# A change to a kernel

A Trainium2 kernel in raw Bass. Each change is traced through the code before it is run; then its result is given, and at the end why.

## The inputs

From the reference program:

~~~python
D_MODEL = 1024
BATCH = 1
SEQ = 256
DEPTH = 1
DEC_BATCH = 8
DEC_SEQ = 8
PAST_LEN = 2048
PAGE_SIZE = 128
D_MIX = D_MODEL
CONV_W = D_MIX // 2
CONV_GROUPS = 8
CONV_K = 3
LRU_W = D_MIX - CONV_W
LRU_HEADS = 8
LRU_HEAD_DIM = LRU_W // LRU_HEADS
LRU_CONV_K = 4
LRU_C = 8.0
N_EXPERTS = 32
TOP_K = 4
D_FF = D_MODEL
SWIGLU_LIMIT = 7.0
SWIGLU_ALPHA = 1.702
MOE_BLOCK = 128
LN_EPS = 1e-5
RMS_EPS = 1e-6
DEEPNORM_ALPHA = (2.0 * DEPTH) ** 0.25
DEEPNORM_BETA = (8.0 * DEPTH) ** -0.25
IN_COLS = 3 * CONV_W + 2 * LRU_W
kernel_name = "hybrid_conv_rglru_moe_decoder_step"
~~~

The reference program's inputs, by name, type and shape:

~~~text
x_prompt: float32 [1, 256, 1024]
x_sample: float32 [8, 8, 1024]
state_conv_a: float32 [1, 8, 2, 512]
state_conv_b: float32 [1, 8, 3, 512]
state_lru_h: float32 [1, 8, 512]
w_in: float32 [1, 1024, 2560]
conv_a_w: float32 [1, 3, 512]
conv_b_w: float32 [1, 4, 512]
conv_b_b: float32 [1, 512]
lru_wa: float32 [1, 8, 64, 64]
lru_ba: float32 [1, 512]
lru_wi: float32 [1, 8, 64, 64]
lru_bi: float32 [1, 512]
lru_lambda: float32 [1, 512]
gn_a: float32 [1, 512]
gn_b: float32 [1, 512]
w_out: float32 [1, 1024, 1024]
ln1_g: float32 [1, 1024]
ln1_b: float32 [1, 1024]
router_w: float32 [1, 1024, 32]
router_b: float32 [1, 32]
exp_w_gate: float32 [1, 32, 1024, 1024]
exp_b_gate: float32 [1, 32, 1024]
exp_w_up: float32 [1, 32, 1024, 1024]
exp_b_up: float32 [1, 32, 1024]
exp_w_down: float32 [1, 32, 1024, 1024]
exp_b_down: float32 [1, 32, 1024]
ln2_g: float32 [1, 1024]
ln2_b: float32 [1, 1024]
~~~

## The kernel

This version passes the check below. Parts that the changes do not touch are left out, as marked.

~~~python
import itertools
import math
from contextlib import ExitStack
import concourse.bass as bass
from concourse import mybir
P = 128
D = 1024
CH = D // P
SEQ = 256
NB, DS = 8, 8
T = SEQ + NB * DS
TILES = [(0, 128), (128, 128), (256, 64)]
# ... lines 13 to 19 left out
NE, TOPK = 32, 4
UT = 64
MAXU = NE + T * TOPK // UT
TABW = MAXU + 2
HALF = D // 2
SLOTW = 4 * D
NSLOT = 6
# ... lines 27 to 30 left out
X1_SHARES = (1, 2, 1)
# ... lines 32 to 45 left out
NORM_ORDER = (0, 2, 1)
GI = 4 + 128
BIAS_AFTER = 20
# ... lines 49 to 55 stand in the diff
    ALU, ACT, AX = mybir.AluOpType, mybir.ActivationFunctionType, mybir.AxisListType
    with ExitStack() as ctx:
        def sb(name, shape, dt=fp32):
            return ctx.enter_context(nc.sbuf_tensor(name, shape, dt))
# ... lines 60 to 64 left out
        ln_g = late_pad[:, 3 * D:4 * D]
        xT = sb("xT", [P, CH, T])
        ident = sb("ident", [P, P])
        ones = sb("ones", [P, P])
        ones_bf = sb("ones_bf", [P, P], bf16)
# ... lines 70 to 83 left out
        unit_steps = sb("unit_steps", [P, T // UT - 1])
# ... lines 85 to 88 left out
        ln_b = sb("ln_b", [P, D])
        stats = sb("stats", [P, 3, 12])
        mean_var = sb("mean_var", [P, 3, 2])
        rstd = sb("rstd", [P, 3])
        shift = sb("shift", [P, 3])
        unit_expert = sb("unit_expert", [1, TABW], i32)
        units_through = sb("units_through", [1, NE], i32)
# ... lines 96 to 99 left out
        def carve(parts, *dims):
            n = math.prod(dims)
            v = area[0:parts, at[0]:at[0] + n]
            at[0] += n
            assert at[0] <= AREA, at[0]
            return v if len(dims) == 1 else v.rearrange("p (a b) -> p a b", b=dims[1])
# ... lines 106 to 110 left out
        mult = carve(P, CT, OW)
# ... lines 112 to 135 left out
        down_bias = ln_b[:, 0:HALF]
# ... lines 137 to 141 left out
        top_v = carve(P, 3, 8)
        exps = carve(P, 3, NE)
        gsum = carve(P, 6)
# ... lines 145 to 155 left out
        start_of = carve(P, NE)
        pos = carve(P, 3, NE)
        first_member = carve(P, 3, UT)
        ended = carve(P, NE)
# ... lines 160 to 165 stand in the diff
        rests = [unit_area[:, 0:D], unit_area[:, D:2 * D]]
        xT_flat = xT[:, :, :].rearrange("p c t -> p (c t)")
        mixT_flat = mixT[:, :, :].rearrange("p c t -> p (c t)")
        x_parts = [xT_flat[:, k * HALF:(k + 1) * HALF].bitcast(bf16) for k in range(5)] + \
            [mixT_flat[:, k * HALF:(k + 1) * HALF].bitcast(bf16) for k in range(3)]
        x_rows = mixT_flat[:, 3 * HALF:4 * HALF]
        xTu = mixT_flat[:, 4 * HALF:5 * HALF]
# ... lines 173 to 178 stand in the diff
        S = {n: sem(n) for n in (
            "params_in gatew_in router_in ln1_in ln2_in "
            "ident_ok four_ok consts_ok pads_ok input_bias_ok hist_ok "
            "xt_psum xt_dve xt_act chan_psum chan_ok lam_dve lam_act lam_ok "
            "proj_done xl_ok gl_ok c_ok bank_dve plain_ok xc_ok gates_psum sig_ok gelu_in gelu_t ath_ok one_m mult_ok "
# ... lines 184 to 190 stand in the diff
            "gate_done gate_free up_done up_free sig_done glu_ok hid_ok banks_open "
            "member_ok gathered rows_ok xu_psum xu_ok hu_psum hu_ok y_done y_ok "
# ... lines 193 to 196 left out
        x_in, x1_ok, ln2_ok = ([sem(f"{n}{t}") for t in range(3)] for n in ("x_in", "x1_ok", "ln2_ok"))
        arrived = [sem(f"arrived{c}") for c in range(CH)]
        piece_in = {3: {0: arrived[0], 3: arrived[1]}, 5: {0: arrived[2], 3: arrived[3]}}
        first_pieces_in = [arrived[4], arrived[5]]
# ... lines 201 to 205 left out
        experts = [a["exp_w_gate"][0], a["exp_w_up"][0], a["exp_w_down"][0]]
# ... lines 207 to 216 left out
        def logits(t):
            return bank[LOGIT_BANKS[t]][:, 0:NE + 8 - TOPK]
# ... lines 219 to 225 left out
        def _(sp):
# ... lines 227 to 249 left out
                sp.dma_start(ring[:, s, :], slot_src(s, 0)).then_inc(slot_loaded[s], 16)
            sp.dma_start(router_w[:, :, :], a["router_w"][0].rearrange("(c p) e -> p c e", p=P))\
# ... lines 252 to 257 stand in the diff
            for i, (g, s) in enumerate(IN_GROUPS[3:]):
                sp.wait_ge(S["proj_done"], CT * (i + 1))
# ... lines 260 to 276 left out
            sp.wait_ge(S["states_sb"], 1)
            for name, col, n in (("prompt_conv_a", OUT_PA, 2), ("prompt_conv_b", OUT_PB, 3),
                                 ("prompt_lru_h", OUT_PH, 1),
                                 ("sample_conv_a", OUT_SA, 16), ("sample_conv_b", OUT_SB, 24),
                                 ("sample_lru_h", OUT_SH, 8)):
                dst = a[name][0]
# ... lines 283 to 294 stand in the diff
                else:
                    sp.wait_ge(slot_loaded[0], e * 16 + 16)
# ... lines 297 to 304 stand in the diff
                for _, c, end in pieces:
                    i = FIRST_PIECES.index((s, c, end))
                    sp.wait_ge(S["chunks_used"], used * len(FIRST_PIECES) + i)
                    sp.sem_inc(S["sp_step"], 1)
                    sp.dma_start(ring[:, s, c * D:end * D], slot_src(s, 1)[:, c * D:end * D])\
                        .then_inc(first_pieces_in[s], 16)
# ... lines 311 to 322 stand in the diff
            with sp.Fori(3, LOOP_END, len(pads)) as e:
                for k in range(len(pads)):
                    expert = sp.value_load(expert_at[0:1, bass.ds(e + k, 1)], min_val=0, max_val=NE - 1)
# ... lines 326 to 331 left out
            for e, s in itertools.product((NE - 2, NE - 1), range(NSLOT)):
                if s == 0:
                    used = sp.value_load(units_through[0:1, e - 1:e], min_val=1, max_val=MAXU)
                sp.wait_ge(freed[s], used)
# ... lines 336 to 354 left out
            for t, (t0, n) in enumerate(TILES):
                for h_ in range(2):
                    cols = slice(h_ * HALF, (h_ + 1) * HALF)
# ... lines 358 to 365 left out
        def _(pool):
            g = nc.gpsimd
            step = [0]
            def settle(ins):
                step[0] += 1
                ins.then_inc(S["pool_step"], 1)
                pool.wait_ge(S["pool_step"], step[0])
# ... lines 373 to 389 left out
            g.tensor_scalar(unit_steps[:, :], iota_i[:, 1:T // UT], UT, None, ALU.mult).then_inc(S["consts_ok"], 1)
# ... lines 391 to 426 left out
            put(OUT_PA, 2, cv_pad[:, :, S0 - 2:S0])
            for j in range(CT):
# ... lines 429 to 446 stand in the diff
                used = pool.value_load(units_through[0:1, before], min_val=1, max_val=MAXU)
                freed = (half_used[0], S["gate_done"], half_used[1], S["up_done"], half_used[2], S["y_done"])
                for s in slots:
                    pool.wait_ge(pad_loaded[s], (e - (s < DIRECT)) * 16)
                    pool.wait_ge(freed[s], used)
                    pool.sem_inc(S["pool_step"], 1)
                    if s > slots[0] or s == 0:
                        before_it = (s - 1) % NSLOT
                        pool.wait_ge(slot_loaded[before_it], (e - (s == 0)) * 16 + 16 * (PRIOR[before_it] + 1))
# ... lines 456 to 458 left out
                    g.tensor_copy(ring[:, s, 3 * D:], src(s)[:, 3 * D:]).then_inc(slot_loaded[s], 16)
# ... lines 460 to 467 left out
            for t in range(2):
                for h_ in range(2):
                    cols = slice(h_ * HALF, (h_ + 1) * HALF)
# ... lines 471 to 474 left out
        def _(act):
            s_ = nc.scalar
            step = [0]
            def settle(ins):
                step[0] += 1
                ins.then_inc(S["act_step"], 1)
                act.wait_ge(S["act_step"], step[0])
# ... lines 482 to 514 left out
            def gate_sigmoids(j):
# ... lines 516 to 518 left out
                for odd in range(2):
                    src = slice(64 * (1 - odd), 64 * (1 - odd) + 64)
                    last = s_.activation(drive[64 * odd:64 * odd + 64, j, :], bank[5][src, 0:OW], ACT.Sigmoid,
                                         bias=input_bias[src, j, odd:odd + 1])
                last.then_inc(S["sig_ok"], 1)
            for j in range(CT):
                act.wait_ge(S["proj_done"], 2 * CT + j + 1)
                s_.copy(gate_c[:, j, :], bank[j][:, 0:T]).then_inc(S["c_ok"], 1)
                gate_sigmoids(j)
            act.wait_ge(S["gelu_in"], 1)
            s_.activation(tmp[:, :, 0:T], tmp[:, :, 0:T], ACT.Tanh, scale=GELU_B).then_inc(S["gelu_t"], 1)
# ... lines 530 to 553 left out
            s_.activation(tmp[:, :, 0:T], plain_a[:, :, 0:T], ACT.Square).then_inc(S["squared"], 1)
# ... lines 555 to 557 left out
            def states_copied():
                act.wait_ge(S["states_psum"], 1)
                s_.copy(states_out, bank[2][0:OUTS, :]).then_inc(S["states_sb"], 1)
            def x1t(t, h_, count):
                act.wait_ge(S["x1t_psum"], count)
                s_.copy(xT[:, 4 * h_:4 * h_ + 4, t * P:(t + 1) * P],
                        bank[((2, 3), (4, 5))[t][h_]][:, :].rearrange("p (c n) -> p c n", c=4))\
                    .then_inc(S["x1t_act"], 1)
            def logit_parts(t):
                n = TILES[t][1]
                act.wait_ge(S["part_psum"], NORM_ORDER.index(t) + 1)
                s_.copy(logit_part[:, t, 0:n], bank[LOGIT_BANKS[t]][:, 0:n]).then_inc(S["part_ok"], 1)
            def root(t):
                n = TILES[t][1]
                act.wait_ge(S["var_ok"], NORM_ORDER.index(t) + 1)
                s_.activation(rstd[0:n, t:t + 1], rstd[0:n, t:t + 1], ACT.Sqrt).then_inc(S["rstd_ok"], 1)
            def normed(t, cols):
                n = TILES[t][1]
                act.wait_ge(S["shift_ok"], NORM_ORDER.index(t) + 1)
                s_.activation(x[0:n, t, cols], x[0:n, t, cols], ACT.Identity, bias=shift[0:n, t:t + 1],
                              scale=rstd[0:n, t:t + 1]).then_inc(S["norm_ok"], 1)
            root(0)
            root(2)
            x1t(0, 0, 1)
            x1t(0, 1, 1)
# ... lines 583 to 588 stand in the diff
            root(1)
# ... lines 590 to 598 stand in the diff
            def high_part(t):
                n = TILES[t][1]
                act.wait_ge(x1_ok[t], X1_SHARES[t])
# ... lines 602 to 611 stand in the diff
                act.wait_ge(S["rest_ok"], t + 1)
                s_.copy(x_parts[3 * t + 1], rests[t]).then_inc(S["mid_ok"], 1)
            act.wait_ge(S["rest_ok"], 3)
            s_.copy(x_parts[7][0:UT, :], rests[0][0:UT]).then_inc(S["mid_ok"], 1)
            s_.copy(x_parts[6][UT:P, :], rests[0][0:UT]).then_inc(S["mid_ok"], 1)
            act.wait_ge(S["banks_open"], 1)
            for t in range(2):
                for h_ in range(2):
                    s_.mul(sum_bank(t, h_), x[:, t, h_ * HALF:(h_ + 1) * HALF], ALPHA).then_inc(S["seeded"], 1)
            act.wait_ge(S["gates_T_psum"], 1)
            for g in range(4):
                rows = slice(g * NE, (g + 1) * NE)
                t = g // 2
                if t == 0:
# ... lines 626 to 632 stand in the diff
                s_.activation(sig, bank[0][:, :], ACT.Sigmoid, scale=SWISH).then_inc(S["sig_done"], 1)
                if more_to_come:
                    act.wait_ge(S["gathered"], u + 2)
                    s_.copy(x_rows, bank[3][:, :]).then_inc(S["rows_ok"], 1)
# ... lines 637 to 643 stand in the diff
                        bank[0][:, 0:3 * GI - UT]).then_inc(S["spread_ok"], 1)
                act.wait_ge(S["y_done"], u + 1)
                act.wait_ge(S["gate_slot_ok"], u + 1)
                if not more_to_come:
                    s_.mul(y_last, bank[1][:, :], gate_slot[:, 0:1]).then_inc(S["y_ok"], 1)
                    return
                s_.mul(y_parts[0], bank[1][:, :], gate_slot[:, 0:1]).then_inc(S["y_hi_ok"], 1)
                act.wait_ge(S["y_rest_ok"], u + 1)
                s_.copy(y_parts[1], bank[1][:, :]).then_inc(S["y_mid_ok"], 1)
# ... lines 653 to 655 left out
            for t in range(2):
                act.wait_ge(S["ln2_var"], t + 1)
                s_.activation(rstd[:, t:t + 1], rstd[:, t:t + 1], ACT.Sqrt).then_inc(S["ln2_rstd"], 1)
                act.wait_ge(S["ln2_rstd"], t + 1)
                for h_ in range(2):
                    cols = slice(h_ * HALF, (h_ + 1) * HALF)
                    act.wait_ge(S["ln2_centred"], 2 * t + h_ + 1)
                    s_.mul(result[:, t, cols], result[:, t, cols], rstd[:, t:t + 1]).then_inc(S["ln2_scaled"], 1)
            act.wait_ge(S["ln2_var"], 3)
            for rows in (slice(UT, P), slice(0, UT)):
                s_.activation(rstd[rows, 2:3], rstd[0:UT, 2:3], ACT.Sqrt).then_inc(S["ln2_rstd"], 1)
        @block.vector
        def _(dve):
            v = nc.vector
            step = [0]
            def settle(ins):
                step[0] += 1
                ins.then_inc(S["dve_step"], 1)
                dve.wait_ge(S["dve_step"], step[0])
# ... lines 675 to 697 left out
            v.tensor_scalar(w, q, 1.0, None, ALU.add).then_inc(S["lam_dve"], 1)
# ... lines 699 to 729 left out
            v.tensor_tensor(bias_parts[0:NE], bias_raw[0:NE], bias_parts[0:NE], ALU.subtract)\
                .then_inc(S["bias_split"], 1)
            v.tensor_copy(bias_sel[:, :], four_ident[0:3 * NE, 0:1].to_broadcast([3 * NE, UT])).then_inc(S["sel_ok"], 1)
            arg = tmp[:, :, 0:T]
            dve.wait_ge(S["gl_ok"], CT)
# ... lines 735 to 741 stand in the diff
                    last = v.tensor_tensor(dst[:, part, :], router_w[:, part, :],
                                           chan[:, :, row + h_].unsqueeze(2).to_broadcast([P, 4, NE]), ALU.mult)
            settle(last)
            v.reduce_sum(const_part[:, 0:NE], gained_w.rearrange("p c e -> p e c"), AX.X)
# ... lines 746 to 758 left out
            v.scalar_tensor_tensor(mult, tmp, 1.0, mult, ALU.add, ALU.mult).then_inc(S["one_m"], 1)
# ... lines 760 to 770 left out
            v.tensor_tensor_scan(h, decay.rearrange("p c w -> p (c w)"), drive.rearrange("p c w -> p (c w)"),
                                 0.0, ALU.mult, ALU.add).then_inc(S["h_ok"], 1)
# ... lines 773 to 784 left out
            v.reduce_sum(sq_sum[:, 0, :], sq.rearrange("p c t -> p t c"), AX.X).then_inc(S["sqb_ok"], 1)
# ... lines 786 to 823 left out
            v.reduce_sum(sq_sum[:, 1, :], sq.rearrange("p c t -> p t c"), AX.X).then_inc(S["sqa_ok"], 1)
# ... lines 825 to 845 left out
            def inverse_variance(t, n, s):
                settle(v.bn_aggr(mean_var[0:n, t, :], stats[0:n, t, :].rearrange("p (a b) -> p a b", b=6)))
                settle(v.tensor_scalar(rstd[0:n, t:t + 1], mean_var[0:n, t, 1:2], LN_EPS, None, ALU.add))
                v.reciprocal(rstd[0:n, t:t + 1], rstd[0:n, t:t + 1]).then_inc(S[s], 1)
            def base_logits(t):
                n, i = TILES[t][1], NORM_ORDER.index(t)
                dve.wait_ge(S["rstd_ok"], i + 1)
                v.tensor_scalar(shift[0:n, t:t + 1], mean_var[0:n, t, 0:1], rstd[0:n, t:t + 1], -1.0,
                                ALU.mult, ALU.mult).then_inc(S["shift_ok"], 1)
                dve.wait_ge(S["shift_ok"], i + 1)
                settle(v.scalar_tensor_tensor(logit_base[0:n, t, :], bank[7][0:n, CONST_COL:CONST_COL + NE],
                                              shift[0:n, t:t + 1], logit_offset[0:n], ALU.mult, ALU.add))
            def affine(t, cols):
                settle(v.scalar_tensor_tensor(x[:, t, cols], x[:, t, cols], mean_var[:, t, 0:1], ln_g[:, cols],
                                              ALU.subtract, ALU.mult))
                v.scalar_tensor_tensor(x[:, t, cols], x[:, t, cols], rstd[:, t:t + 1], ln_b[:, cols],
                                       ALU.mult, ALU.add).then_inc(x1_ok[t], 1)
            dve.wait_ge(S["ln1_in"], 32)
            def residual(t):
                n, i = TILES[t][1], NORM_ORDER.index(t)
                dve.wait_ge(S["out_psum"], i + 1)
                dve.wait_ge(S["lru_left"], 3)
# ... lines 868 to 870 left out
            def half_residual(t, h_, done):
                cols = slice(h_ * HALF, (h_ + 1) * HALF)
                dve.wait_ge(S["out_psum"], done)
                v.scalar_tensor_tensor(x[:, t, cols], bank[CONV_BANKS[t][h_]][:, :], rms[:, 3 + t:4 + t], x[:, t, cols],
# ... lines 875 to 922 stand in the diff
                    last = v.tensor_scalar(member[:, t, :], iota_s[:, :], unit_base[:, u], where(t),
                                           ALU.add, ALU.is_equal)
                last.then_inc(S["member_ok"], 1)
            dve.wait_ge(S["rank_psum"], 4)
# ... lines 927 to 936 left out
            v.reduce_sum(expert_col, ended, AX.X).then_inc(S["expert_col_ok"], 1)
# ... lines 938 to 957 left out
            dve.wait_ge(S["expert_psum"], 1)
            v.tensor_scalar(unit_expert[:, :], bank[1][0:1, 0:TABW], float(NE - 1), None, ALU.min)\
                .then_inc(S["tab_ok"], 1)
            dve.wait_ge(S["exp_ok"], 3)
# ... lines 962 to 967 left out
            settle(v.tensor_tensor(gate_rest, gate_of, gate_parts[:, :, :, 0], ALU.subtract))
            settle(v.tensor_copy(gate_parts[:, :, :, 1], gate_rest))
# ... lines 970 to 977 stand in the diff
                v.tensor_tensor(rests[t], x[:, t, :], x_parts[3 * t], ALU.subtract).then_inc(S["rest_ok"], 1)
            dve.wait_ge(S["rest_ok"], 2)
            dve.wait_ge(S["mid_ok"], 1)
            v.tensor_tensor(x_parts[2], rests[0], x_parts[1], ALU.subtract).then_inc(S["parts_ok"], 1)
# ... lines 982 to 987 left out
            v.tensor_tensor(x_parts[5], rests[1], x_parts[4], ALU.subtract).then_inc(S["parts_ok"], 1)
# ... lines 989 to 997 left out
            def unit(u, then=None):
                dve.wait_ge(S["gate_done"], u + 1)
                v.tensor_scalar(bank[0][:, :], bank[0][:, :], LIMIT, None, ALU.min).then_inc(S["gate_free"], 1)
                if then:
                    next_expert, next_unit = then
                    dve.wait_ge(S["gated_ok"], u + 1)
                    members(lambda t: place[:, t, next_expert], next_unit)
                dve.wait_ge(S["sig_done"], u + 1)
                v.tensor_tensor(hid, bank[0][:, :], sig, ALU.mult).then_inc(S["glu_ok"], 1)
                dve.wait_ge(S["up_done"], u + 1)
                v.tensor_scalar(bank[1][:, :], bank[1][:, :], LIMIT, -LIMIT, ALU.min, ALU.max)\
                    .then_inc(S["up_free"], 1)
                dve.wait_ge(S["up_free"], u + 1)
                dve.wait_ge(S["glu_ok"], u + 1)
                v.scalar_tensor_tensor(hid, bank[1][:, :], 1.0, hid, ALU.add, ALU.mult).then_inc(S["hid_ok"], 1)
                dve.wait_ge(S["spread_ok"], u + 1)
                if not then:
                    for t in range(3):
                        last = v.reduce_sum(gate_part[:, t:t + 1], spread_last[:, t * GI:t * GI + 4], AX.X)
                    settle(last)
                    v.reduce_sum(gate_slot[:, :], gate_part[:, :], AX.X).then_inc(S["gate_slot_ok"], 1)
                else:
                    v.reduce_sum(gate_slot[:, :], spread[:, :, 0:4], AX.XY).then_inc(S["gate_slot_ok"], 1)
                    dve.wait_ge(S["gu_bias_used"], u + 1)
                    v.tensor_copy(bias_sel[:, :], four_ident[0:3 * NE, next_expert].to_broadcast([3 * NE, UT]))\
                        .then_inc(S["sel_ok"], 1)
                    dve.wait_ge(S["member_ok"], u + 4)
                    gated_members(member, next_expert)
                    dve.wait_ge(S["y_hi_ok"], u + 1)
                    v.scalar_tensor_tensor(bank[1][:, :], bank[1][:, :], gate_slot[:, 0:1], y_parts[0],
                                           ALU.mult, ALU.subtract).then_inc(S["y_rest_ok"], 1)
                    dve.wait_ge(S["y_mid_ok"], u + 1)
                    v.tensor_tensor(y_parts[2], bank[1][:, :], y_parts[1], ALU.subtract).then_inc(S["y_ok"], 1)
# ... lines 1031 to 1036 left out
            for t in range(2):
# ... lines 1038 to 1040 left out
                for h_ in range(2):
                    cols = slice(h_ * HALF, (h_ + 1) * HALF)
# ... lines 1043 to 1059 left out
        def _(pe):
            mm = nc.tensor.matmul
# ... lines 1062 to 1174 left out
            def x1t(t, chunks, done):
# ... lines 1176 to 1181 left out
                last.then_inc(S["x1t_psum"], 1)
            def router(t, chunks, copied):
                t0, n = TILES[t]
                pe.wait_ge(S["x1t_act"], copied)
# ... lines 1186 to 1190 left out
            def logit_sum(t):
                n = TILES[t][1]
                pe.wait_ge(S["part_ok"], NORM_ORDER.index(t) + 1)
                mm(bank[LOGIT_BANKS[t]][0:n, 0:NE], logit_part[:, t, 0:n], four_ident[:, :], start=True, stop=True)\
                    .then_inc(S["logit_psum"], 1)
            def stay_warm(n, b=6):
                for _ in range(n):
                    mm(bank[b][:, 0:CH * NE], ident[:, :], router_w[:, :, :].rearrange("p c e -> p (c e)"),
                       start=True, stop=True)
            whole, lower, upper = range(CH), range(4), range(4, CH)
# ... lines 1201 to 1206 left out
            router(0, whole, 2).then_inc(S["part_psum"], 1)
            x1t(1, upper, 4)
            logit_sum(0)
            router(2, whole, 3).then_inc(S["part_psum"], 1)
            router(1, lower, 4)
            router(1, upper, 5).then_inc(S["part_psum"], 1)
            logit_sum(2)
            logit_sum(1)
            states_rows()
# ... lines 1216 to 1249 stand in the diff
            members_of(rank_of[1], 0, every, True)
            members_of(rank_of[1], 2, every, False)
            rank_in_tile(rank_of[1], 1, every, False)
            for t, (t0, n) in enumerate(TILES):
# ... lines 1254 to 1261 stand in the diff
                        last = mm(bank[3][side * UT:(side + 1) * UT, :], member[:, k // 3, :],
                                  x_parts[k][:, side * HALF:(side + 1) * HALF], start=k == 0, stop=k == 7,
                                  skip_group_check=True)
                last.then_inc(S["gathered"], 1)
            def transposed(b, src, s):
                for c in range(4):
                    last = nc.tensor.transpose(bank[b][:, c * P:(c + 1) * P],
                                               src.rearrange("p (k c) -> p c k", c=4)[:, c, :], ident[:, :])
# ... lines 1270 to 1296 stand in the diff
                        pe.wait_ge(slot_loaded[2 * m + hf], e * 16 + 16 * (PRIOR[2 * m + hf] + 1))
                    w = slot(2 * m + hf)
# ... lines 1299 to 1304 stand in the diff
                            last = mm(bank[b][side * UT:(side + 1) * UT, :], lhsT,
                                      w[:, c, side * HALF:(side + 1) * HALF],
                                      start=m == 2 and hf == 0 and c == 0, stop=end, skip_group_check=True)
                        if m == 0 and (hf, c + 1) in [(s_, end_) for s_, _, end_ in FIRST_PIECES]:
                            last.then_inc(S["chunks_used"], 1)
                    if hf == 0:
                        last.then_inc(half_used[m], 1)
                        if between:
                            between()
                last.then_inc(S[s], 1)
# ... lines 1315 to 1319 left out
            def gated_biases():
                pe.wait_ge(S["down_bias_in"], 64)
                for g, t, h_ in ((0, 0, 0), (1, 0, 1), (2, 1, 0), (3, 1, 1), (0, 2, 0), (1, 2, 1)):
                    rows = slice(g * NE, (g + 1) * NE)
                    cols = slice(0, P) if t < 2 else slice(P, P + UT)
# ... lines 1325 to 1335 left out
            def last_combine():
                pe.wait_ge(S["spread_ok"], n_last + 1)
                pe.wait_ge(S["y_ok"], n_last + 1)
                for t, (t0, n) in enumerate(TILES):
                    for h_ in range(2):
                        rows = slice(UT * h_, UT * h_ + UT)
# ... lines 1342 to 1354 stand in the diff
                    pe.wait_ge(S["low_zero"], 1)
                    pe.wait_ge(S["member_ok"], u + 4)
                    gather()
                pe.wait_ge(S["hid_ok"], u + 1)
                transposed(1, hid, "hu_psum")
                if more_to_come:
                    pe.wait_ge(S["rows_ok"], u + 2)
                    transposed(3, x_rows, "xu_psum")
                pe.wait_ge(S["glu_ok"], u + 1)
                pe.wait_ge(S["gated_ok"], u + 1)
                for t, (t0, n) in enumerate(TILES):
                    last = mm(bank[0][:, t * GI:t * GI + 4 + n], scatter[0:n, t, :], gate_and_ident[0:n, t, 0:4 + n],
                              start=True, stop=True)
                last.then_inc(S["spread_psum"], 1)
                pe.wait_ge(S["hu_ok"], u + 1)
                product(1, 2, hTu, "y_done", e, pieces=not more_to_come)
            def later_units(first, end):
                with pe.Fori(first, end) as before:
# ... lines 1373 to 1379 stand in the diff
            gated_biases()
            later_units(BIAS_AFTER, n_last - 1)
            e = pe.value_load(unit_expert[0:1, bass.ds(n_last, 1)], min_val=0, max_val=NE - 1)
# ... lines 1383 to 1407 left out
~~~

## The check

Each version is built for the chip and then run in the instruction-level simulator with its race detector on. The run must end, and the outputs must be finite and agree with the reference within bounds. A version can fail by a data race, a semaphore race, a deadlock, NaN or inf, wrong values, a read of memory that it has not written, or a refusal by the build. The simulator fills memory that was never written with NaN and refuses most reads of bytes that still belong to an earlier tile.

## Change 1, to the kernel above

~~~diff
--- before.py
+++ after.py
@@ -49,7 +49,8 @@
 EARLY, LATE, LATER_BY = slice(2, 10), slice(10, 18), 8
 LOOP_END = 28
 DIRECT = 2
-FIRST_PIECES = [(0, 0, 1), (0, 1, 2), (1, 0, 2)]
+FIRST_PIECES = [(s, c, c + 1) for s in range(2) for c in range(3)]
+FIRST_T_BANKS = (5, 2)
 def hybrid_layer(nc, a):
     fp32, bf16 = mybir.dt.float32, mybir.dt.bfloat16
     i32, u32 = mybir.dt.int32, mybir.dt.uint32
@@ -160,6 +161,8 @@
         expert_col = carve(P, 1)
         first_place = carve(P, 3)
         gate_rest = carve(P, 3, NE)
+        first_steps = carve(1, T // UT - 1)
+        first_more = carve(1, 1)
         hTu, hid, sig, y_most = (unit_area[:, i * HALF:(i + 1) * HALF] for i in range(4))
         spread_last, y_last = y_most[:, 0:3 * GI - UT], sig
         y_parts = [y_most.bitcast(bf16)[:, 0:HALF], y_most.bitcast(bf16)[:, HALF:], y_least]
@@ -173,6 +176,9 @@
         states_out = mixT_flat[0:OUTS, 0:CW]
         bias_raw = mixT_flat[0:3 * NE, 0:2 * D].rearrange("p (m n) -> p m n", m=2)
         chosen = sb("chosen", [P, 3, NE], bf16)
+        first_chosen = sb("first_chosen", [P, 4], bf16)
+        first_norm = sb("first_norm", [P, 2, 8])
+        first_units = sb("first_units", [1, 1], i32)
         expert_at = sb("expert_at", [1, NE], i32)
         gate_part = sb("gate_part", [P, 3])
         bank = [ctx.enter_context(nc.psum_tensor(f"bank{i}", [P, 512], fp32)) for i in range(8)]
@@ -184,7 +190,7 @@
             "x_scaled h_ok sqb_ok rmsb_psum rmsb_in rmsb_ok yb_ok conv_ok gained_ok squared sqa_ok rmsa_psum rmsa_in rmsa_ok "
             "cv_ok states_ok states_psum states_sb states_dma "
             "lru_psum lru_left out_psum resid_ok chunks_used var_ok rstd_ok shift_ok norm_ok "
-            "x1t_psum x1t_act part_psum part_ok logit_psum top_ok exp_ok chosen_ok rank_psum "
+            "x1t_psum x1t_act part_psum part_ok logit_psum top_ok exp_ok chosen_ok first_chosen_ok first_read rank_psum "
             "expert_col_ok expert_psum tab_ok bias_in bias_split gu_bias_used down_bias_in gates_T_psum gates_T_ok "
             "hi_ok rest_ok mid_ok low_zero parts_ok "
             "sel_ok "
@@ -252,6 +258,9 @@
                 .then_inc(S["router_in"], 16)
             sp.dma_start(router_b[:, :], a["router_b"].partition_broadcast(P).rearrange("p o n -> p (o n)"))\
                 .then_inc(S["router_in"], 16)
+            for i, name in enumerate(("ln1_g", "ln1_b")):
+                sp.dma_start(first_norm[:, i, :].rearrange("p (s c) -> p s c", c=4),
+                             a[name][0].rearrange("(s p c) -> p s c", s=2, c=4)).then_inc(S["router_in"], 16)
             for v, name in ((ln_g, "ln1_g"), (ln_b, "ln1_b")):
                 sp.dma_start(v[:, :], a[name].partition_broadcast(P).rearrange("p o n -> p (o n)"))\
                     .then_inc(S["ln1_in"], 16)
@@ -283,12 +292,6 @@
                 if "conv" in name:
                     dst = dst.rearrange("b k c -> (b k) c")
                 sp.dma_start(dst, states_out[col:col + n, :]).then_inc(S["states_dma"], 16)
-            for t in range(3):
-                sp.wait_ge(x1_ok[t], X1_SHARES[t])
-            for g in range(4):
-                h_ = g % 2
-                sp.dma_start(down_bias[g * NE:(g + 1) * NE, :], a["exp_b_down"][0][:, h_ * HALF:(h_ + 1) * HALF])\
-                    .then_inc(S["down_bias_in"], 16)
             def pad_load(s, e, dst, expert):
                 if s < NSLOT - 1:
                     sp.wait_ge(slot_loaded[s + 1], e * 16 + 16 * PRIOR[s + 1])
@@ -297,8 +300,7 @@
                 sp.sem_inc(S["sp_step"], 1)
                 sp.dma_start(dst, slot_src(s, expert)).then_inc(pad_loaded[s], 16)
             sp.wait_ge(S["tab_ok"], 1)
-            used = sp.value_load(units_through[0:1, 0:1], min_val=1, max_val=MAXU)
-            second = sp.value_load(expert_at[0:1, 2:3], min_val=0, max_val=NE - 1)
+            used = sp.value_load(first_units[0:1, 0:1], min_val=1, max_val=MAXU)
             sp.sem_inc(S["chunks_used"], len(FIRST_PIECES) - 1)
             for s, done in ((0, half_used[0]), (1, S["gate_done"])):
                 pieces = [p for p in FIRST_PIECES if p[0] == s]
@@ -311,12 +313,20 @@
                 sp.wait_ge(done, used)
                 sp.sem_inc(S["sp_step"], 1)
                 sp.dma_start(ring[:, s, end * D:], slot_src(s, 1)[:, end * D:]).then_inc(first_pieces_in[s], 16)
-            sp.wait_ge(first_pieces_in[0], 64)
+            for t in range(3):
+                sp.wait_ge(x1_ok[t], X1_SHARES[t])
+            for g in range(4):
+                h_ = g % 2
+                sp.dma_start(down_bias[g * NE:(g + 1) * NE, :], a["exp_b_down"][0][:, h_ * HALF:(h_ + 1) * HALF])\
+                    .then_inc(S["down_bias_in"], 16)
+            sp.wait_ge(first_pieces_in[0], 80)
             sp.sem_inc(slot_loaded[0], 16)
+            sp.wait_ge(S["tab_ok"], 2)
+            second = sp.value_load(expert_at[0:1, 2:3], min_val=0, max_val=NE - 1)
             sp.wait_ge(S["seeded"], 6)
             sp.wait_ge(S["parts_ok"], 3)
             sp.dma_start(pad_of(2, 0), slot_src(0, second)).then_inc(pad_loaded[0], 16)
-            sp.wait_ge(first_pieces_in[1], 48)
+            sp.wait_ge(first_pieces_in[1], 80)
             sp.sem_inc(slot_loaded[1], 16)
             for s in range(1, NSLOT):
                 pad_load(s, 2, pad_of(2, s), second)
@@ -429,18 +439,19 @@
                 last = put_samples(j, OUT_SA, 2, cv_pad[:, j, samples], SEG - 2)
             last.then_inc(S["states_ok"], 1)
             pool.wait_ge(S["ln1_in"], 32)
-            pool.wait_ge(S["norm_ok"], 1)
+            pool.wait_ge(S["first_read"], 1)
+            settle(g.tensor_tensor(x[:, 0, :], x[:, 0, :], ln_g[:, :], ALU.mult))
+            g.tensor_tensor(x[:, 0, :], x[:, 0, :], ln_b[:, :], ALU.add).then_inc(x1_ok[0], 1)
             pool.wait_ge(x1_ok[0], 1)
+            pool.wait_ge(S["gathered"], 1)
+            settle(g.tensor_tensor(x[:, 1, 0:HALF], x[:, 1, 0:HALF], ln_g[:, 0:HALF], ALU.mult))
+            g.tensor_tensor(x[:, 1, 0:HALF], x[:, 1, 0:HALF], ln_b[:, 0:HALF], ALU.add).then_inc(x1_ok[1], 1)
             settle(g.tensor_tensor(x[0:UT, 2, :], x[0:UT, 2, :], ln_g[0:UT, :], ALU.mult))
             g.tensor_tensor(x[0:UT, 2, :], x[0:UT, 2, :], ln_b[0:UT, :], ALU.add).then_inc(x1_ok[2], 1)
             pool.wait_ge(x1_ok[2], 1)
-            pool.wait_ge(S["norm_ok"], 2)
-            settle(g.tensor_tensor(x[:, 1, 0:HALF], x[:, 1, 0:HALF], ln_g[:, 0:HALF], ALU.mult))
-            g.tensor_tensor(x[:, 1, 0:HALF], x[:, 1, 0:HALF], ln_b[:, 0:HALF], ALU.add).then_inc(x1_ok[1], 1)
-            pool.wait_ge(x1_ok[1], 2)
             pool.wait_ge(S["out_psum"], 4)
             g.memset(x_parts[7][UT:P, :], 0.0).then_inc(S["low_zero"], 1)
-            pool.wait_ge(S["tab_ok"], 1)
+            pool.wait_ge(S["tab_ok"], 2)
             pool.wait_ge(S["parts_ok"], 3)
             pool.wait_ge(S["low_zero"], 1)
             def move_pads(e, before, src, slots=range(NSLOT)):
@@ -583,6 +594,7 @@
             act.wait_ge(S["x1t_psum"], 2)
             s_.copy(xT[:, :, 2 * P:T], bank[0][:, :].rearrange("p (c n) -> p c n", c=CH)).then_inc(S["x1t_act"], 1)
             normed(2, slice(0, D))
+            normed(0, slice(0, D))
             x1t(1, 0, 3)
             logit_parts(0)
             x1t(1, 1, 4)
@@ -590,9 +602,19 @@
             logit_parts(2)
             logit_parts(1)
             normed(1, slice(0, HALF))
+            normed(1, slice(HALF, D))
+            states_copied()
+            act.wait_ge(S["gathered"], 1)
+            s_.copy(x_rows, bank[7][:, :]).then_inc(S["rows_ok"], 1)
+            act.wait_ge(S["router_in"], 64)
+            for side in range(2):
+                for c in range(4):
+                    at_c = slice(c * P + side * UT, c * P + side * UT + UT)
+                    act.wait_ge(S["xu_psum"], c // 2 + 1)
+                    s_.activation(xTu[:, at_c], bank[FIRST_T_BANKS[c // 2]][:, at_c], ACT.Identity,
+                                  bias=first_norm[:, 1, 4 * side + c:4 * side + c + 1],
+                                  scale=first_norm[:, 0, 4 * side + c:4 * side + c + 1]).then_inc(S["xu_ok"], 1)
             for i, t in enumerate(NORM_ORDER):
-                if i == 2:
-                    states_copied()
                 act.wait_ge(S["top_ok"], i + 1)
                 s_.activation(exps[:, t, :], logits(t)[:, 0:NE], ACT.Exp, bias=gsum[:, t:t + 1])\
                     .then_inc(S["exp_ok"], 1)
@@ -602,10 +624,6 @@
                 s_.copy(x_parts[3 * t][0:n, :], x[0:n, t, :]).then_inc(S["hi_ok"], 1)
             act.wait_ge(S["out_psum"], 4)
             high_part(0)
-            act.wait_ge(S["gathered"], 1)
-            s_.copy(x_rows, bank[7][:, :]).then_inc(S["rows_ok"], 1)
-            act.wait_ge(S["xu_psum"], 1)
-            s_.copy(xTu, bank[3][:, :]).then_inc(S["xu_ok"], 1)
             high_part(1)
             high_part(2)
             for t in range(2):
@@ -626,7 +644,7 @@
                     s_.copy(gates_T[rows, P:], bank[3][0:NE, 2 * P:T])
                 last = s_.copy(gates_T[rows, 0:P], bank[3][0:NE, t * P:(t + 1) * P])
             last.then_inc(S["gates_T_ok"], 1)
-            act.wait_ge(S["tab_ok"], 1)
+            act.wait_ge(S["tab_ok"], 2)
             n_last = act.value_load(last_unit[0:1, 0:1], min_val=NE - 1, max_val=MAXU - 1)
             def unit(u, more_to_come):
                 act.wait_ge(S["gate_free"], u + 1)
@@ -637,7 +655,7 @@
                 act.wait_ge(S["hu_psum"], u + 1)
                 s_.copy(hTu, bank[1][:, :]).then_inc(S["hu_ok"], 1)
                 if more_to_come:
-                    act.wait_ge(S["xu_psum"], u + 2)
+                    act.wait_ge(S["xu_psum"], u + 3)
                     s_.copy(xTu, bank[3][:, :]).then_inc(S["xu_ok"], 1)
                 act.wait_ge(S["spread_psum"], u + 1)
                 s_.copy(spread.rearrange("p t n -> p (t n)")[:, 0:3 * GI - UT] if more_to_come else spread_last,
@@ -735,7 +753,7 @@
             settle(v.tensor_tensor(arg, gl, gl, ALU.mult))
             settle(v.tensor_scalar(arg, arg, GELU_A, 1.0, ALU.mult, ALU.add))
             v.tensor_tensor(arg, arg, gl, ALU.mult).then_inc(S["gelu_in"], 1)
-            dve.wait_ge(S["router_in"], 32)
+            dve.wait_ge(S["router_in"], 64)
             for dst, row in ((gained_w, ROW_LG), (shifted_w, ROW_LB)):
                 for h_ in range(2):
                     part = slice(4 * h_, 4 * h_ + 4)
@@ -875,48 +893,56 @@
                                        ALU.mult, ALU.add).then_inc(S["resid_ok"], 1)
                 dve.wait_ge(S["resid_ok"], done)
                 settle(v.bn_stats(stats[:, t, 6 * h_:6 * h_ + 6], x[:, t, cols]))
-            def best_experts(t):
+            def first_choice(t):
                 n, i = TILES[t][1], NORM_ORDER.index(t)
                 dve.wait_ge(S["logit_psum"], i + 1)
                 settle(v.scalar_tensor_tensor(logits(t)[0:n, 0:NE], logits(t)[0:n, 0:NE], rstd[0:n, t:t + 1],
                                               logit_base[0:n, t, :], ALU.mult, ALU.add))
                 if n < P:
                     settle(v.tensor_copy(logits(t)[n:P, 0:NE], logits(t)[0:n, 0:NE]))
+                settle(v.max(top_v[:, t, :], logits(t)[:, 0:NE]))
+                v.tensor_tensor(first_chosen[:, t:t + 1], logits(t)[:, 0:1], top_v[:, t, TOPK - 1:TOPK], ALU.is_ge)\
+                    .then_inc(S["first_chosen_ok"], 1)
+            def best_experts(t):
+                dve.wait_ge(S["first_chosen_ok"], 3)
+                v.tensor_scalar(gsum[:, t:t + 1], top_v[:, t, 0:1], -1.0, None, ALU.mult).then_inc(S["top_ok"], 1)
                 v.memset(logits(t)[:, NE:], BELOW)
-                settle(v.max(top_v[:, t, :], logits(t)[:, 0:NE]))
                 settle(v.memset(top_v[:, t, TOPK:], BELOW))
                 settle(v.match_replace(replaced[:, t, :], top_v[:, t, :], logits(t), TAKEN))
                 v.tensor_tensor(chosen[:, t, :], logits(t)[:, 0:NE], replaced[:, t, 0:NE], ALU.not_equal)\
                     .then_inc(S["chosen_ok"], 1)
-                v.tensor_scalar(gsum[:, t:t + 1], top_v[:, t, 0:1], -1.0, None, ALU.mult).then_inc(S["top_ok"], 1)
             residual(0)
             settle(v.memset(ends[:, 0:1], 0.0))
             residual(2)
             half_residual(1, 0, 3)
             base_logits(0)
             base_logits(2)
-            dve.wait_ge(S["x1t_psum"], 1)
-            affine(0, slice(0, D))
             place_of_row = bank[0][:, 0:UT]
             dve.wait_ge(S["x1t_act"], 3)
             v.tensor_scalar(place_of_row, iota_s[:, :], 1.0, None, ALU.add)
             half_residual(1, 1, 4)
             inverse_variance(1, P, "var_ok")
             def first_members(t, rank_at):
-                settle(v.scalar_tensor_tensor(first_place[:, t:t + 1], rank_at, 1.0, chosen[:, t, 0:1], ALU.add, ALU.mult))
+                settle(v.scalar_tensor_tensor(first_place[:, t:t + 1], rank_at, 1.0, first_chosen[:, t:t + 1], ALU.add, ALU.mult))
                 v.tensor_scalar(first_member[:, t, :], place_of_row, first_place[:, t:t + 1], None,
                                 ALU.is_equal).then_inc(S["member_ok"], 1)
             rank = bank[6][:, 0:3 * NE].rearrange("p (t e) -> p t e", e=NE)
-            best_experts(0)
+            first_choice(0)
             base_logits(1)
-            best_experts(2)
+            first_choice(2)
             dve.wait_ge(S["rank_psum"], 1)
             first_members(0, bank[5][:, 0:1])
-            best_experts(1)
+            first_choice(1)
             dve.wait_ge(S["rank_psum"], 2)
             first_members(2, bank[6][:, 0:1])
             dve.wait_ge(S["rank_psum"], 3)
             first_members(1, bank[5][:, 1:2])
+            settle(v.tensor_scalar(first_steps, unit_steps[0:1, :], bank[5][0:1, 2:3], None, ALU.is_lt))
+            settle(v.reduce_sum(first_more, first_steps, AX.X))
+            v.tensor_scalar(first_units[:, :], first_more, 1.0, None, ALU.add).then_inc(S["tab_ok"], 1)
+            for t in NORM_ORDER:
+                best_experts(t)
+            dve.wait_ge(S["gathered"], 1)
             affine(1, slice(HALF, D))
             def members(where, u):
                 for t in range(3):
@@ -970,8 +996,7 @@
             settle(v.tensor_tensor(gate_parts[:, :, :, 2], gate_rest, gate_parts[:, :, :, 1], ALU.subtract))
             dve.wait_ge(S["member_ok"], 3)
             gated_members(first_member, slice(0, 1))
-            dve.wait_ge(S["tab_ok"], 1)
-            dve.wait_ge(S["gathered"], 1)
+            dve.wait_ge(S["tab_ok"], 2)
             dve.wait_ge(S["gated_ok"], 1)
             for t in range(2):
                 dve.wait_ge(S["hi_ok"], t + 1)
@@ -1216,34 +1241,51 @@
             def rank_in_tile(out, t, experts, alone):
                 n = TILES[t][1]
                 before_it = earlier_bf[:, :] if t < 2 else earlier_twice[:, :, :].rearrange("p a n -> p (a n)")
-                return mm(out, before_it, chosen[0:n, t, experts], start=alone, stop=True)
-            def members_of(out, t, experts, first):
+                return mm(out, before_it, experts(t)[0:n], start=alone, stop=True)
+            def members_of(out, t, experts, first, last=False):
                 n = TILES[t][1]
-                return mm(out, ones_bf[0:n, :], chosen[0:n, t, experts], start=first, stop=False)
+                return mm(out, ones_bf[0:n, :], experts(t)[0:n], start=first, stop=last)
             def first_gather(t):
                 n = TILES[t][1]
-                pe.wait_ge(x1_ok[t], X1_SHARES[t])
+                pe.wait_ge(S["norm_ok"], {2: 1, 0: 2, 1: 4}[t])
                 for side in range(2):
                     last = mm(bank[7][side * UT:(side + 1) * UT, :], first_member[0:n, t, :],
                               x[0:n, t, side * HALF:(side + 1) * HALF], start=t == 0, stop=t == 1,
                               skip_group_check=True)
                 return last
-            one, every = slice(0, 1), slice(0, NE)
+            def one(t):
+                return first_chosen[:, t:t + 1]
+            def every(t):
+                return chosen[:, t, :]
             rank_of = [bank[6][:, t * NE:(t + 1) * NE] for t in range(3)]
-            stay_warm(2, 5)
-            pe.wait_ge(S["chosen_ok"], 1)
+            pe.wait_ge(S["first_chosen_ok"], 1)
             rank_in_tile(bank[5][:, 0:1], 0, one, True).then_inc(S["rank_psum"], 1)
-            pe.wait_ge(S["chosen_ok"], 2)
+            pe.wait_ge(S["first_chosen_ok"], 2)
             members_of(bank[6][:, 0:1], 0, one, True)
             rank_in_tile(bank[6][:, 0:1], 2, one, False).then_inc(S["rank_psum"], 1)
             pe.wait_ge(S["member_ok"], 1)
-            first_gather(0)
-            pe.wait_ge(S["chosen_ok"], 3)
+            first_gather(0).then_inc(S["first_read"], 1)
+            pe.wait_ge(S["first_chosen_ok"], 3)
             members_of(bank[5][:, 1:2], 0, one, True)
             members_of(bank[5][:, 1:2], 2, one, False)
-            rank_in_tile(bank[5][:, 1:2], 1, one, False).then_inc(S["rank_psum"], 1)
+            rank_in_tile(bank[5][:, 1:2], 1, one, False)
+            members_of(bank[5][:, 2:3], 0, one, True)
+            members_of(bank[5][:, 2:3], 2, one, False)
+            members_of(bank[5][:, 2:3], 1, one, False, True).then_inc(S["rank_psum"], 1)
             pe.wait_ge(S["member_ok"], 2)
             first_gather(2)
+            pe.wait_ge(S["member_ok"], 3)
+            first_gather(1).then_inc(S["gathered"], 1)
+            pe.wait_ge(S["rows_ok"], 1)
+            pe.wait_ge(S["tab_ok"], 1)
+            pe.wait_ge(S["states_sb"], 1)
+            for b in FIRST_T_BANKS:
+                for c in range(4):
+                    if FIRST_T_BANKS[c // 2] == b:
+                        last = nc.tensor.transpose(bank[b][:, c * P:(c + 1) * P],
+                                                   x_rows.rearrange("p (k c) -> p c k", c=4)[:, c, :], ident[:, :])
+                last.then_inc(S["xu_psum"], 1)
+            pe.wait_ge(S["chosen_ok"], 3)
             rank_in_tile(rank_of[0], 0, every, True)
             members_of(rank_of[2], 0, every, True)
             rank_in_tile(rank_of[2], 2, every, False)
@@ -1254,8 +1296,6 @@
                 last = mm(bank[6][:, 3 * NE:4 * NE], ones_bf[0:n, :], chosen[0:n, t, :],
                           start=t == 0, stop=t == 2)
             last.then_inc(S["rank_psum"], 1)
-            pe.wait_ge(S["member_ok"], 3)
-            first_gather(1).then_inc(S["gathered"], 1)
             def gather():
                 for k in range(8):
                     for side in range(2):
@@ -1270,27 +1310,20 @@
                 last.then_inc(S[s], 1)
             def open_bank(b):
                 return mm(bank[b][:, :], ones_bf[0:3 * NE, :], bias_parts[:, 0, 0:HALF], start=True, stop=True)
-            pe.wait_ge(S["bias_split"], 1)
-            open_bank(5)
-            pe.wait_ge(S["states_sb"], 1)
-            open_bank(2)
-            pe.wait_ge(S["exp_ok"], 2)
-            pe.wait_ge(S["rows_ok"], 1)
-            transposed(3, x_rows, "xu_psum")
-            pe.wait_ge(S["exp_ok"], 3)
-            open_bank(4)
-            pe.wait_ge(S["expert_col_ok"], 1)
-            mm(bank[1][0:1, 0:TABW], expert_col[0:TABW, :], ident[0:TABW, 0:TABW], start=True, stop=True)\
-                .then_inc(S["expert_psum"], 1)
+            def expert_row():
+                pe.wait_ge(S["exp_ok"], 3)
+                pe.wait_ge(S["expert_col_ok"], 1)
+                mm(bank[1][0:1, 0:TABW], expert_col[0:TABW, :], ident[0:TABW, 0:TABW], start=True, stop=True)\
+                    .then_inc(S["expert_psum"], 1)
             def gates_transposed():
-                pe.wait_ge(S["tab_ok"], 1)
-                open_bank(7)
+                for b in (5, 2, 4, 7):
+                    open_bank(b)
                 open_bank(6).then_inc(S["banks_open"], 1)
                 pe.wait_ge(S["gated_ok"], 1)
                 for t, (t0, n) in enumerate(TILES):
                     last = nc.tensor.transpose(bank[3][0:NE, t0:t0 + n], gate_of[0:n, t, :], ident[0:n, 0:n])
                 last.then_inc(S["gates_T_psum"], 1)
-            def product(b, m, left, s, e, between=None, pieces=False):
+            def product(b, m, left, s, e, between=None, pieces=False, first=False):
                 for hf in range(2):
                     by_piece = pieces and 2 * m + hf in piece_in
                     if not by_piece:
@@ -1299,6 +1332,8 @@
                     for c in range(4):
                         if by_piece and c in piece_in[2 * m + hf]:
                             pe.wait_ge(piece_in[2 * m + hf][c], 32)
+                        if first:
+                            pe.wait_ge(S["xu_ok"], 4 * hf + c + 1)
                         lhsT = left[:, c * P + hf * UT:c * P + hf * UT + UT]
                         end = hf == 1 and c == 3
                         for side in range(2):
@@ -1342,13 +1377,16 @@
                         last = mm(sum_bank(t, h_), spread_last[rows, t * GI + 4:t * GI + 4 + n], y_last[rows, :],
                                   start=False, stop=True, skip_group_check=True)
                     last.then_inc(S["combined"], 1)
-            def unit(u, e, results=None, more_to_come=True):
+            def unit(u, e, results=None, more_to_come=True, up_results=None):
                 pe.wait_ge(S["sel_ok"], u + 1)
                 biased(0, 0)
-                pe.wait_ge(S["xu_ok"], u + 1)
-                product(0, 0, xTu, "gate_done", e, between=results)
+                if not up_results:
+                    pe.wait_ge(S["xu_ok"], u + 8)
+                product(0, 0, xTu, "gate_done", e, between=results, first=bool(up_results))
+                if up_results:
+                    pe.wait_ge(S["tab_ok"], 2)
                 biased(1, 1).then_inc(S["gu_bias_used"], 1)
-                product(1, 1, xTu, "up_done", e, pieces=not more_to_come)
+                product(1, 1, xTu, "up_done", e, between=up_results, pieces=not more_to_come)
                 if more_to_come:
                     pe.wait_ge(S["gates_T_ok"], 1)
                     pe.wait_ge(S["parts_ok"], 3)
@@ -1373,7 +1411,8 @@
                     e = pe.value_load(unit_expert[0:1, bass.ds(before + 1, 1)], min_val=0, max_val=NE - 1)
                     pe.wait_ge(S["spread_ok"], before + 1)
                     unit(before + 1, e, lambda: combine(before))
-            unit(0, 0, gates_transposed)
+            pe.wait_ge(S["bias_split"], 1)
+            unit(0, 0, expert_row, up_results=gates_transposed)
             n_last = pe.value_load(last_unit[0:1, 0:1], min_val=NE - 1, max_val=MAXU - 1)
             pe.wait_ge(S["seeded"], 6)
             later_units(0, BIAS_AFTER)
~~~

### Trace

1. The hunks in order.
 - Constants: `FIRST_PIECES` grows from 3 to 6 entries; `FIRST_T_BANKS = (5, 2)` is new.
 - Carves: `first_steps` (4 floats) and `first_more` (1). SBUF: `first_chosen`, `first_norm`, `first_units`.
 - Semaphores: `first_chosen_ok`, `first_read`.
 - SP: two more DMAs on `router_in` (total 64); the `down_bias` load moves later; `used` comes from `first_units`; `first_pieces_in` thresholds become 80; `tab_ok` gets a second level.
 - Pool: gamma and beta for all of tile 0, after `first_read`; tiles 1 (first half) and 2 after `gathered`.
 - ACT: `normed(0, 0:D)` and `normed(1, HALF:D)` are added; `states_copied` moves; `xTu` is made by eight activations.
 - DVE: `first_choice` is split from `best_experts`; `affine(0)` is removed; `first_units` is made; a `gathered` wait precedes `affine(1, HALF:D)`.
 - PE: first ranks use `first_chosen`; first gathers read normalised `x`; transposes go to banks 5 and 2; `expert_row` and `gates_transposed` run inside unit 0.

2. Do the piece counts close? Slot 0 had two pieces, a remainder and 64 in all, so one 16 beyond the 48 comes from elsewhere. Now there are three pieces, a remainder and that extra: 80. For slot 1, 48 in the old code was one piece, the remainder and the extra; now 80 again. `chunks_used` rises by 6 per unit, SP adds 5, and `used * 6 + i` with i = 0 needs 6(used-1)+1 from PE, which is the first piece of the last unit. With i = 5 it needs 6·used. The counts agree.

3. Can the later `down_bias` load deadlock? It follows waits on at most 5 units (T/UT = 5) of expert 0. `gated_biases` needs it only after `later_units(0, BIAS_AFTER)`, with `BIAS_AFTER = 20`. No cycle.

4. `first_units`: `unit_steps` is 64, 128, 192, 256; the count of steps below `bank[5][0:1, 2:3]`, plus 1, is the unit number. That bank column is the three-tile sum ended by `members_of(..., first=False, last=True)` and signalled by `rank_psum` 3. The two settles order the DVE chain. SP's read follows `tab_ok` 1, and the later tables wait for `tab_ok` 2. Both increments are DVE's, in program order.

5. Bank reuse. Is bank 5 overwritten by the transposes before its ranks are read? PE waits `tab_ok` 1, which follows the DVE read of column 2. Bank 2 waits `states_sb`. Bank 7 is written by `first_gather(0)` after `member_ok` 1, which on DVE comes after the settled `base_logits(1)`. Banks 5 and 2 are reopened only after product 0 has waited `xu_ok` up to 8; bank 4 after `exp_ok` 3 in `expert_row`; bank 6 after `tab_ok` 2. All are held by those lines.

6. `xTu` counts: unit 0 gives 8 increments, later units one each, so unit u needs u + 8: unit 1 waits 9. `xu_psum` is raised twice for unit 0, so ACT's u + 3 gives 3 at u = 0. These agree.
 `first_norm`'s scale and bias columns are `4 * side + c`, matching the `(s p c)` layout and the transposed `x_rows`. Activation from PSUM with [P,1] operands is legal.

7. `router_in`: the printed DVE wait rises to 64 and ACT waits 64. If a wait for 32 stood in left-out lines, four DMAs on one semaphore could satisfy it early; those lines are not printed, so nothing is concluded.

8. Does `top_ok` still hold ACT off the logits bank? `best_experts` now increments `top_ok` before `v.memset(logits(t)[:, NE:], BELOW)` and before `match_replace` and the `not_equal` read. ACT's `Exp` reads `logits(t)[:, 0:NE]` after `top_ok` alone. The Trainium skill's PSUM page says two engines must not access one bank and quadrant at once, even at disjoint columns. Formerly `top_ok` came last, so that pair was ordered. Now it is not by any semaphore. The bytes do not overlap between write and read: DVE writes columns from NE up, ACT reads below NE. On likely timing ACT first waits for PE's transposes and does eight activations, while DVE starts `best_experts(0)` right after `tab_ok` 1, so tile 0 may well be past. This is a possible bank conflict that depends on the schedule and on how the detector treats banks.

9. The normalisation of tile 1. ACT now runs `normed(1, slice(HALF, D))`, which writes `x = x * rstd + shift` in place, with shift = -mean·rstd. PE's `first_gather(1)` waits `norm_ok` 4 (tile 2 gives 1, tile 0 gives 2, the halves of tile 1 give 3 and 4), so it reads normalised data. It then raises `gathered`.
 DVE waits `gathered` and runs `affine(1, slice(HALF, D))`. Is `affine` now only gamma and beta? Its printed body is outside every hunk, and the hunk offsets (+18 at line 735 and +18 at 875) leave no net change between them: `x - mean_var[:, t, 0:1]`, times `ln_g`, then times `rstd`, plus `ln_b`. So it subtracts the mean and scales by `rstd` again.

10. Run with numbers: for a row with mean m and inverse deviation r, columns 512 to 1023 of rows 128 to 255 become ((x-m)r - m)·r·g + b, instead of (x-m)r·g + b. In the earlier version ACT normalised only columns 0 to 511 of tile 1 and `affine` took raw `x`. Could r be 1? The `x` being normalised is the residual sum, scaled with ALPHA = 2^0.25 ≈ 1.19 on the input plus the mixer's output, so r is not 1 in general; a unit-variance input alone gives r ≈ 0.84.
 For comparison, Pool applies only `ln_g` and `ln_b` to tiles 0 and 2 and to the first half of tile 1, which is right.

11. Where do the wrong columns go? `high_part(1)` and `rests[1]` take `x` into the parts gathered for later units, and `seeded` takes ALPHA times `x` into the result. The second norm rescales rows, but half of each row is off relative to the other half, so it does not remove the error. Values stay finite.

12. Weighing: the double normalisation in step 9 is certain on every schedule. The bank conflict in step 8 needs DVE and ACT to coincide, or a detector strict about banks. No deadlock was found. The forecast is finite wrong outputs for rows 128 to 255, with a PSUM conflict as the lesser possibility.

Verdict before the run: it gives wrong values (chance of passing: 4 in 100).

### Result

The version failed with a data race.

~~~text
PsumBankConflict: PSUM bank conflict (core 0): Activation READ(bank1) and the earlier DVE READ(bank1) both use PSUM bank 1, partitions 0-31, and nothing orders them: the earlier instruction is DVE instruction #182 and engine Activation is only synchronized with DVE instructions through #178.
Prior Instruction I-1895 : DVE TensorTensor wait:S[dve_step]>=74 out=[dt.bfloat16@chosen_set:[[96, 128], [1, 32]]] in=[dt.float32@bank1_set:[[512, 128], [1, 32]], dt.float32@unit_area_set+384:[[2048, 128], [1, 32]]] op=AluOpType.not_equal  update:S[chosen_ok]++1
Current Instruction I-1468 : ACT Activation wait:S[top_ok]>=1 out=[dt.float32@unit_area_set+516:[[2048, 128], [1, 32]]] in=[dt.float32@bank1_set:[[512, 128], [1, 32]], dt.float32@unit_area_set+612:[[2048, 128], [1, 1]], 1, 0] func=ActivationFunctionType.Exp  update:S[exp_ok]++1
~~~

## Trying a fix

Step 8: ACT I-1468 (`Exp`) holds only `top_ok` >= 1, covering DVE through #178; I-1895, the `not_equal` read of `bank1`, is #182. Restoring `top_ok` as the last increment orders them. Step 9's double normalisation in `affine` is a second certain fault, mended too.

~~~diff
--- before.py
+++ after.py
@@ -875,8 +875,6 @@
                                               shift[0:n, t:t + 1], logit_offset[0:n], ALU.mult, ALU.add))
             def affine(t, cols):
-                settle(v.scalar_tensor_tensor(x[:, t, cols], x[:, t, cols], mean_var[:, t, 0:1], ln_g[:, cols],
-                                              ALU.subtract, ALU.mult))
-                v.scalar_tensor_tensor(x[:, t, cols], x[:, t, cols], rstd[:, t:t + 1], ln_b[:, cols],
-                                       ALU.mult, ALU.add).then_inc(x1_ok[t], 1)
+                settle(v.tensor_tensor(x[:, t, cols], x[:, t, cols], ln_g[:, cols], ALU.mult))
+                v.tensor_tensor(x[:, t, cols], x[:, t, cols], ln_b[:, cols], ALU.add).then_inc(x1_ok[t], 1)
             dve.wait_ge(S["ln1_in"], 32)
             def residual(t):
@@ -906,5 +904,4 @@
             def best_experts(t):
                 dve.wait_ge(S["first_chosen_ok"], 3)
-                v.tensor_scalar(gsum[:, t:t + 1], top_v[:, t, 0:1], -1.0, None, ALU.mult).then_inc(S["top_ok"], 1)
                 v.memset(logits(t)[:, NE:], BELOW)
                 settle(v.memset(top_v[:, t, TOPK:], BELOW))
@@ -912,4 +909,5 @@
                 v.tensor_tensor(chosen[:, t, :], logits(t)[:, 0:NE], replaced[:, t, 0:NE], ALU.not_equal)\
                     .then_inc(S["chosen_ok"], 1)
+                v.tensor_scalar(gsum[:, t:t + 1], top_v[:, t, 0:1], -1.0, None, ALU.mult).then_inc(S["top_ok"], 1)
             residual(0)
             settle(v.memset(ends[:, 0:1], 0.0))
~~~

With `top_ok` raised last, as before the change, `Exp` starts after every DVE access to that tile's logits. `affine` now applies only gamma and beta to columns that `normed` has already normalised, with the same single `x1_ok` increment. No count or space total changes. The remaining risk is a fault in unit 0, where the first product now overlaps the expert tables built in left-out DVE lines; the printed waits appear to order the banks. Chance of passing: 77 in 100.

The patched version passed the check.

The run confirms both edits together; the patched version was not run on a chip. The order edit cures the bank conflict and gives up the overlap of `Exp` with that tile's `match_replace` and `not_equal`. Waiting for `chosen_ok` at `i + 1` in ACT beside `top_ok` would order the same reads. The `affine` hunk was not run alone, and the wrong values that it mends were never seen; by the code it is needed.

## Why change 1 failed

The rule is the one that step 8 took from the Trainium skill's PSUM page: ScalarE and VectorE accesses to one bank and quadrant at once collide, and reads count against reads. A wait covers the instruction that raises the count and what DVE completed before it, not what follows.

Before the change the `gsum` line closed `best_experts`, so the single `top_ok` wait covered the `BELOW` memset, `match_replace` and the `not_equal` read.

On a chip an actual overlap raises `PSUM_COLLISION` and mostly gives colliding readers wrong data. Whether the two would coincide there is not run.

The trace in hindsight. Step 8 found the moved `top_ok` and said that no semaphore orders the pair, then discounted it: "On likely timing ACT first waits for PE's transposes". A race is judged by ordering, not by likely timing. The page cited in that step counts reads against reads, and the printed `Exp` wait holds no DVE count beyond `top_ok`. Step 8 names the `not_equal` read, but its argument from bytes weighs only DVE's writes against ACT's reads. Its close, that the conflict depends on the schedule, is false of the missing order. Step 12 therefore ranked a fault met earlier below one that only shows in compared outputs; the order is missing on every schedule.

Steps 9 and 10 stand by the code: the printed `affine` subtracts the mean and applies `rstd` after `normed(1, slice(HALF, D))`.

Step 5 stands: the lines that it names are the same in the patched version. It leaves out ACT's earlier copy out of bank 5 in `x1t(1, 1, 4)`, which PE waits out in `router(1, upper, 5)`.

To carry over. When an instruction carrying a semaphore increment moves earlier, list every access that now falls after it and can conflict with what the waiter does. In PSUM that includes any access by another engine to the same bank and quadrant, reads and disjoint columns included; in SBUF it includes an access to the same bytes where either side writes. Require an ordering for each, by this semaphore or another, rather than a guess about timing.
